# A change to a kernel

A Trainium2 kernel in raw Bass. Each change is traced through the code before it is run; then its result is given, and at the end why.

## The inputs

From the reference program:

~~~python
D_MODEL = 2048
BATCH = 1
SEQ = 256
DEPTH = 2
DEC_BATCH = 8
DEC_SEQ = 8
PAST_LEN = 256
PAGE_SIZE = 128
N_EVEN = (DEPTH + 1) // 2
N_ODD = DEPTH // 2
W_LRU = D_MODEL // 2
H_LRU = 16
BLK_LRU = W_LRU // H_LRU
CONV_LRU = 4
LRU_C = 8.0
H_ATT = 8
DV = (D_MODEL // 2) // H_ATT
DH = DV // 2
W_ATT = H_ATT * DV
W_IN_EVEN = 3 * W_ATT + 2 * W_LRU
W_OUT_EVEN = W_ATT + W_LRU
W_SC = D_MODEL
SC_CONV = 3
D_FF = 4 * D_MODEL
ROPE_THETA = 10000.0
RMS_EPS = 1e-6
Q_BLOCK = 128
NEG_INF = -1e30
kernel_name = "hybrid_rglru_diffattn_shortconv_decode_step"
~~~

The reference program's inputs, by name, type and shape:

~~~text
x_prompt: float32 [1, 256, 2048]
x_sample: float32 [8, 8, 2048]
cache_k: float32 [1, 20, 128, 8, 128]
cache_v: float32 [1, 20, 128, 8, 128]
state_lru_h: float32 [1, 8, 1024]
state_lru_conv: float32 [1, 8, 3, 1024]
state_sconv: float32 [1, 8, 2, 2048]
page_table: int32 [8, 2]
c_prompt: float32 [1, 2048]
c_sample: float32 [8, 2048]
norm_mix: float32 [2, 2048]
norm_mlp: float32 [2, 2048]
ada_mix_w: float32 [2, 2048, 6144]
ada_mix_b: float32 [2, 6144]
ada_mlp_w: float32 [2, 2048, 6144]
ada_mlp_b: float32 [2, 6144]
mlp_w1: float32 [2, 2048, 8192]
mlp_w2: float32 [2, 8192, 2048]
w_in_even: float32 [1, 2048, 5120]
w_out_even: float32 [1, 2048, 2048]
lru_conv_w: float32 [1, 4, 1024]
lru_conv_b: float32 [1, 1024]
lru_wa: float32 [1, 16, 64, 64]
lru_ba: float32 [1, 16, 64]
lru_wx: float32 [1, 16, 64, 64]
lru_bx: float32 [1, 16, 64]
lru_lam: float32 [1, 1024]
q_norm: float32 [1, 64]
k_norm: float32 [1, 64]
lambda_q1: float32 [1, 64]
lambda_k1: float32 [1, 64]
lambda_q2: float32 [1, 64]
lambda_k2: float32 [1, 64]
subln: float32 [1, 128]
w_in_odd: float32 [1, 2048, 6144]
sconv_w: float32 [1, 3, 2048]
w_out_odd: float32 [1, 2048, 2048]
~~~

## The kernel

This version passes the check below. Parts that the changes do not touch are left out, as marked.

~~~python
from contextlib import ExitStack, contextmanager
import numpy as np
import concourse.bass as bass
from concourse import mybir
F32 = mybir.dt.float32
F32R = mybir.dt.float32r
I32 = mybir.dt.int32
ALU = mybir.AluOpType
ACT = mybir.ActivationFunctionType
AX_X = mybir.AxisListType.X
P = 128
D = 2048
KT = D // P
SEQ, NB, DS = 256, 8, 8
TS = NB * DS
T = SEQ + TS
NC = 1 + NB
# ... lines 18 to 20 left out
FF = 8192
BLOCKS = FF // D
PAST, PAGE = 256, 128
PAGES = PAST // PAGE
# ... lines 25 to 34 stand in the diff
NEG = -1e30
GELU_C = 0.7978845608028654
ROW = {}
# ... lines 38 to 70 left out
    fold = np.zeros((P, NC))
# ... lines 72 to 92 left out
class Tally:
    def __init__(self):
        self.base, self.off = 0, 0
    @property
    def now(self):
        return self.base + self.off
    def up(self, n=1):
        self.off += n
        return self.now
@contextmanager
def looped(eng, lo, hi, per):
    if hi - lo == 1:
        yield lo
        return
    before = [(t, t.base, t.off) for t in per]
    with eng.Fori(lo, hi) as i:
        for t, base, off in before:
            t.base, t.off = base + i * per[t], off - lo * per[t]
        yield i
    for t, base, off in before:
        added = t.off - (off - lo * per[t])
        assert added == per[t], f"a turn adds {added}, not {per[t]}"
        t.base, t.off = base, off + (hi - lo) * per[t]
def trunk_kernel(nc, A, O):
    with ExitStack() as ctx:
# ... lines 118 to 124 left out
        def at(name, offset, shape, dt=F32):
            return nc.alloc_sbuf_tensor_at(name, shape, dt, offset=offset)
# ... lines 127 to 130 left out
        TILE = 4 * T
        xT = new("xT", [P, KT, T])
        RH = region(2 * KT * TILE)
        h_hi = at("h_hi", RH, [P, KT, T], F32R)
        h_lo = at("h_lo", RH + KT * TILE, [P, KT, T], F32R)
        RU = region(2 * KT * TILE)
        u_hi = at("u_hi", RU, [P, KT, T], F32R)
        u_lo = at("u_lo", RU + KT * TILE, [P, KT, T], F32R)
        raw = new("raw", [P, SLOTS, 4, COLS])
        RW = region(2 * 4 * SLOTS * 4 * COLS)
        w_hi = at("w_hi", RW, [P, SLOTS, 4, COLS], F32R)
# ... lines 142 to 148 stand in the diff
        rstd = new("rstd", [P, T])
        amp = new("amp", [P, KT, NC])
# ... lines 151 to 171 left out
        cs = new("cs", [P, KT, 32])
        ares = new("ares", [P, GCOLS])
# ... lines 174 to 216 left out
        srow_out = at("srow_out", RM, [18, D])
# ... lines 218 to 227 stand in the diff
            return aux[:, 0, SEQ * r:SEQ * r + SEQ]
# ... lines 229 to 235 left out
        def sems(text):
            out = [sem(n) for n in text.split()]
            assert not names & set(text.split())
            names.update(text.split())
            return out if len(out) > 1 else out[0]
# ... lines 241 to 243 left out
        pair_free = sems("pair_free")
        relu_out = sems("relu_out")
        wide_in = [sem(f"wide_in{s}") for s in range(WIDE)]
        first_in = [sem(f"first_in{s}") for s in range(FIRST)]
        first_used = sem("first_used")
        narrow_in = sem("narrow_in")
        wide_used, narrow_used = sems("wide_used narrow_used")
        amp_ready = sems("amp_ready")
        in_id, in_tab, in_far, in_c, in_rows = sems("in_id in_tab in_far in_c in_rows")
        in_x = [sem("in_x_first"), sem("in_x_second")]
        vec_steps = sems("vec_steps")
        setup_t, setup_e = sems("setup_t setup_e")
        x_even, x_odd, x_squared = sems("x_even x_odd x_squared")
# ... lines 257 to 263 stand in the diff
        u_val, u_hi_ready, u_ready = sems("u_val u_hi_ready u_ready")
        qk_sq, qk_ms, qk_log, qk_root, qk_norm, qk_rot, qk_ready = sems("qk_sq qk_ms qk_log qk_root qk_norm qk_rot qk_ready")
        tok_t, tok_ready = sems("tok_t tok_ready")
        p_score, p_max, p_exp, p_w, p_wT, p_pt, p_o, p_out = sems("p_score p_max p_exp p_w p_wT p_pt p_o p_out")
        tab_in = sems("tab_in")
# ... lines 269 to 283 left out
        def slab(W, row, col):
            def at_chunk(s):
                return W[row + 512 * s:row + 512 * (s + 1), bass.ds(col, COLS)].rearrange("(k p) n -> p k n", p=P)
            return at_chunk
        def ada_slab(W, k, col):
# ... lines 289 to 298 stand in the diff
        OPENING = [0, 4, 1, 5, 2, 6, 3, 7, 8, 9]
        BURSTS = [2, 2, 1, 1, 1, 1, 0, 0]
        @block.sync
        def _(sp):
            K, KW, KN = Tally(), Tally(), Tally()
            def load(src):
                slot = K.off % SLOTS
                if not (isinstance(K.now, int) and K.now < SLOTS):
                    sp.wait_ge(lo_ready, K.now - 3)
                sp.dma_start(raw[:, slot, :, :], src).then_inc(landed[slot], 16)
                K.up()
# ... lines 310 to 312 left out
            def ada_first(n):
                slot = n % FIRST
                if n >= FIRST:
# ... lines 316 to 327 stand in the diff
                    sp.wait_ge(narrow_used, KN.now)
                sp.dma_start(narrow[:, :, :], ada_burst(ADA[a], tiles[0], g * GCOLS)).then_inc(narrow_in, 16)
                KN.up()
            def turn_with_ada(src1, a, g, after):
                sources = [src1(s) for s in range(SLOTS)]
                if after is not None:
                    sources += [after(s) for s in range(SLOTS)]
                for n in range(4):
# ... lines 336 to 350 stand in the diff
                ada_first(n)
            load(opening[0])
# ... lines 353 to 366 left out
            for s in (2, 3):
                load(halves[0](s))
# ... lines 369 to 379 stand in the diff
            matrix(A["w_out_even"][0], 8, 2)
            def mlp_weights(layer):
                return A["mlp_w1"][layer], A["mlp_w2"][layer].rearrange("(b s k p) n -> b s p k n", b=BLOCKS, s=SLOTS, p=P)
            def inward(W2, b, j):
                return lambda s: W2[bass.ds(b, 1), s, :, :, bass.ds(j * COLS, COLS)].rearrange("o p k n -> p (o k) n")
            def feed_forward(layer, b):
                W1, W2 = mlp_weights(layer)
                with looped(sp, 0, KT // 2, {K: 4}) as j:
# ... lines 388 to 409 stand in the diff
                    load_quad(slab(A["w_in_odd"][0], 0, end + (part * D - COLS)))
# ... lines 411 to 414 left out
        def _(pool):
# ... lines 416 to 467 left out
                    store(O["y_s"], ytok[0:TS, 2, :])
# ... lines 469 to 475 stand in the diff
                for _ in range(n):
                    slot = K.off % SLOTS
                    act.wait_ge(landed[slot], (K.now - slot) * 4 + 16)
                    if not (isinstance(K.now, int) and K.now < SLOTS):
                        act.wait_ge(chunk_used, K.now - 3)
                    fn(w_hi[:, slot], raw[:, slot], ACT.Copy).then_inc(hi_ready, 1)
# ... lines 482 to 492 stand in the diff
                    act.wait_ge(fold_done, AG.now)
                fn(ares[:, :], acc, ACT.Copy).then_inc(ada_copied, 1)
                AG.up()
# ... lines 496 to 591 left out
                N[0] += 1
# ... lines 593 to 604 stand in the diff
                    act.wait_ge(u_val, U.now + 1)
# ... lines 606 to 631 stand in the diff
            root()
# ... lines 633 to 666 left out
            for i in range(4):
                split()
                act.wait_ge(g_poly, i + 1)
# ... lines 670 to 681 stand in the diff
# ... lines 682 to 693 left out
                if i != 8:
                    n = i if i < 8 else i - 1
                    tok, cols = (vtok, ktok)[n // 8], slice((n % 8) * P, (n % 8) * P + P)
# ... lines 697 to 704 stand in the diff
                    for k in range(4):
                        qb, n = k // 2, k % 2
                        part = p_s[:, h % 2, n, 0:P] if qb == 0 else p_s[:, h % 2, n, P:384]
# ... lines 708 to 710 left out
                if h >= 1:
# ... lines 712 to 714 left out
# ... lines 715 to 722 stand in the diff
# ... lines 723 to 725 left out
            for b in range(NB):
                act.wait_ge(s_max, b + 1)
# ... lines 728 to 735 stand in the diff
# ... lines 736 to 738 left out
            fn(small[:, 1, 12:16], small[:, 1, 8:12], ACT.Ln, scale=1.0 / DV, bias=C("eps")).then_inc(s_log, 1)
# ... lines 740 to 759 left out
# ... lines 760 to 766 stand in the diff
# ... lines 767 to 784 left out
# ... lines 785 to 791 stand in the diff
            with looped(act, 0, KT // 2, {K: 12, G: 3}) as j:
# ... lines 793 to 816 left out
        def _(dve):
            K, G, U, steps = Tally(), Tally(), Tally(), Tally()
            G.off = 2
            N = [0]
# ... lines 821 to 826 left out
            def split(n=4):
                for _ in range(n):
                    slot = K.off % SLOTS
                    dve.wait_ge(hi_ready, K.now + 1)
                    v.tensor_tensor(w_lo[:, slot], raw[:, slot], w_hi[:, slot].bitcast(F32), ALU.subtract
                                    ).then_inc(lo_ready, 1)
                    K.up()
# ... lines 834 to 856 left out
            def parameters():
# ... lines 858 to 863 left out
                step(v.tensor_scalar(hb[:, 1], vec[:, ROW["lru_bx"]:ROW["lru_bx"] + LT], 0.5, None, ALU.mult))
                step(v.tensor_scalar(subln[:, :], V("subln"), 1.0 - LAM_INIT, None, ALU.mult))
# ... lines 866 to 872 stand in the diff
                dve.wait_ge(fold_done, AG.now)
# ... lines 874 to 879 stand in the diff
                first, count = UNITS[u]
                if first >= 8:
                    dve.wait_ge(h_ready, H_READY[N[0]] + u - 1)
                v.tensor_tensor(tmp4[:, first // 4 % 2, first % 4:first % 4 + count], xT[:, first:first + count, :],
                                rstd[:, :].unsqueeze(1).broadcast_to([P, count, T]), ALU.mult).then_inc(h_scaled, 1)
# ... lines 885 to 982 left out
                step(v.scalar_tensor_tensor(lam[:, 1:2], C("second"), lam[:, 0:1], C("first"), ALU.mult, ALU.add))
# ... lines 984 to 1058 left out
            def last_pairs(n):
                split()
                residual(0, 12, n, squares=True)
                split(3)
# ... lines 1063 to 1085 stand in the diff
                        extra[n]()
                out0()
# ... lines 1088 to 1099 stand in the diff
                    v.tensor_tensor(mtmp[:, r], mtmp[:, r], mtmp[:, r], ALU.mult).then_inc(u_val, 1)
                    U.up()
# ... lines 1102 to 1120 stand in the diff
                            residual(0, i * 4, n)
                            split()
                            residual(1, i * 4 + 2, n)
                        split()
# ... lines 1125 to 1140 stand in the diff
                G.up()
            def conv_and_gelu(i):
                gate = pj[:, bass.ds(i * 2 + 24, 2), :]
# ... lines 1144 to 1204 left out
            dve.wait_ge(pair_free, G.now)
            v.tensor_copy(lstage[:, :, 0:3], xl_p[:, :, SEQ:SEQ + 3])
# ... lines 1207 to 1218 stand in the diff
            def qk_normed(i):
# ... lines 1220 to 1222 left out
            def qk_turned(i):
# ... lines 1224 to 1228 left out
                v.tensor_tensor(pj[:, qk_tile(i), :], a_t1[:, i % 2], a_t2[:, i % 2], ALU.add).then_inc(qk_ready, 1)
            for i in range(17):
                if i < 16:
# ... lines 1232 to 1239 stand in the diff
                if h >= 2:
# ... lines 1241 to 1263 left out
                ins.then_inc(p_w, 1)
# ... lines 1265 to 1274 stand in the diff
            step(v.memset(s_pt[:, :, :, :], 0.0))
# ... lines 1276 to 1289 left out
            for b in range(NB):
# ... lines 1291 to 1293 left out
                step(v.scalar_tensor_tensor(s_s[:, PAST:T], mm[:, 2, 0, PAST:T], SCALE, const[:, c0:c0 + TS],
# ... lines 1295 to 1308 stand in the diff
                now, before = 8 * (b % 4), 8 * ((b - 1) % 4)
                if b:
                    dve.wait_ge(s_o, b)
                    v.memset(s_pt[:, :, :, before:before + 8], 0.0)
# ... lines 1313 to 1319 stand in the diff
                            small[:, 1, 12:16].unsqueeze(2).broadcast_to([P, 4, P]), ALU.mult).then_inc(s_norm, 1)
            def low(n, turn):
                first = 4 * n if n < 2 else 16 + 4 * n
# ... lines 1323 to 1354 left out
            with looped(dve, 1, 3, {K: 8, G: 2, X: 2, SQ: 2, steps: 4}) as i:
                split()
                residual(0, i * 4, 0, squares=True)
                split()
# ... lines 1359 to 1365 stand in the diff
            with looped(dve, 0, KT // 2, {K: 12, G: 3, U: 1, steps: 5, Z: 1}) as j:
# ... lines 1367 to 1412 left out
        def _(pe):
            K, G, R, F, KF, KW, KN = Tally(), Tally(), Tally(), Tally(), Tally(), Tally(), Tally()
            N = [0]
            def mul(out, lhsT, rhs, first, last):
                return nc.tensor.matmul(out, lhsT, rhs, start=first, stop=last)
# ... lines 1418 to 1447 left out
            def ada_tile_in(k, w):
                strip = slice(32 * (k % 4), 32 * (k % 4) + 32)
                return mul(acc[strip, :], cs[:, k, :], w, k < 4, k >= KT - 4)
            def ada_first(count):
                for n in range(KF.now, KF.now + count):
                    slot, c = n % FIRST, n % 8
                    if c == 0 and n:
                        pe.wait_ge(ada_copied, F.now)
                    pe.wait_ge(first_in[slot], 16 * (n // FIRST + 1))
# ... lines 1457 to 1471 stand in the diff
                pe.wait_ge(narrow_in, KN.now * 16 + 16)
                for k in tiles:
                    ins = ada_tile_in(k, narrow[:, k % NARROW, :])
                ins.then_inc(narrow_used, 1)
                KN.up()
            def fold():
                if not (isinstance(F.now, int) and F.now == 0):
                    pe.wait_ge(mod_ready, F.now)
                F.up()
                pe.wait_ge(ada_copied, F.now)
# ... lines 1482 to 1487 stand in the diff
                pair(0, hi, lo, inputs, free[0], count, before=burst(0))
                pair(1, hi, lo, None, free[1]() if free[1] else None, count, before=burst(8),
                     between=after or (lambda s: fold() if s == 2 else None))
            def h_inputs(count):
                def wait(s, kk):
                    if s == 0 and kk < 3:
                        pe.wait_ge(h_ready, count + kk + 1)
                    elif kk == 0:
                        pe.wait_ge(h_ready, count + s + 3)
                return wait
# ... lines 1498 to 1603 left out
            for i in range(4):
# ... lines 1605 to 1615 stand in the diff
                if i < 16:
# ... lines 1617 to 1620 left out
                if i != 8:
# ... lines 1622 to 1627 left out
                    for tt in range(3):
                        rows = P if tt < 2 else TS
# ... lines 1630 to 1641 stand in the diff
                if h >= 2:
                    pe.wait_ge(p_max, h - 1)
                for n in range(2):
                    half = slice(DH * n, DH * n + DH)
                    mul(mm[:, h % 2, n, 0:P], pj[half, h, 0:P], pj[half, 8 + h, 0:P], True, True)
                    ins = mul(mm[:, h % 2, n, P:384], pj[half, h, P:SEQ], pj[half, 8 + h, 0:SEQ], True, True)
# ... lines 1648 to 1664 stand in the diff
                cols, out = slice(P * h, P * h + P), p_sum(r)
# ... lines 1666 to 1673 stand in the diff
# ... lines 1674 to 1690 left out
            for b in range(NB):
# ... lines 1692 to 1700 left out
                for a in range(2):
                    for j in range(4):
# ... lines 1703 to 1721 stand in the diff
                    for k in range(3):
                        rows = P if k < 2 else TS
                        keys = page[:, k, :] if k < 2 else vtok[0:TS, 2, :]
                        for j in range(4):
                            h = 4 * half + j
                            at_col = 256 * (b // 4) + P * half
                            ins = nc.tensor.matmul(aux[32 * j:32 * j + 32, 0, at_col:at_col + P], s_pt[0:rows, k, h, :],
# ... lines 1729 to 1737 stand in the diff
            ins.then_inc(s_back, 1)
# ... lines 1739 to 1760 left out
            for j in range(LT):
                bank = (mm[0:36, 2, 0, :], aux[0:36, 0, :])[j // 4]
# ... lines 1763 to 1796 stand in the diff
                    pair(r, h_hi, h_lo, inputs if r == 0 else None, (pair_free, G.now))
# ... lines 1798 to 1806 left out
            with looped(pe, 1, 4, {K: 8, G: 2}):
                pair(0, u_hi, u_lo)
# ... lines 1809 to 1815 stand in the diff
# ... lines 1816 to 1847 left out
~~~

## The check

Each version is built for the chip and then run in the instruction-level simulator with its race detector on. The run must end, and the outputs must be finite and agree with the reference within bounds. A version can fail by a data race, a semaphore race, a deadlock, NaN or inf, wrong values, a read of memory that it has not written, or a refusal by the build. The simulator fills memory that was never written with NaN and refuses most reads of bytes that still belong to an earlier tile.

## Change 1, to the kernel above

~~~diff
--- before.py
+++ after.py
@@ -25,10 +25,10 @@
 SLOTS = 4
 COLS = 256
 GCOLS = 512
-WIDE = 8
+WIDE = 4
 FIRST = 7
 NARROW = 4
-GROUPS = 3 * D // GCOLS
+PARTS = 3
 EPS = 1e-6
 LAM_INIT = 0.2
 SCALE = DH ** -0.5
@@ -142,7 +142,7 @@
         w_lo = at("w_lo", RW + 4 * SLOTS * 4 * COLS, [P, SLOTS, 4, COLS], F32R)
         narrow = new("narrow", [P, NARROW, GCOLS])
         wide_first = at("wide_first", RU + 8192, [P, FIRST - 2, 2, GCOLS])
-        wide_later = at("wide_later", RW, [P, WIDE, 2, GCOLS])
+        wide_later = at("wide_later", RW, [P, WIDE, D])
         const = new("const", [P, NCONST])
         vec = new("vec", [P, NVEC])
         mod = new("mod", [P, 4, 48, NC])
@@ -218,10 +218,12 @@
         mm = ctx.enter_context(nc.psum_tensor("mm", [P, 3, 2, 512], F32))
         aux = ctx.enter_context(nc.psum_tensor("aux", [P, 2, 512], F32))
         acc = aux[:, 1, :]
+        acc_gate = mm[:, 2, 1, :]
         folded = mm[:, 2, 1, 448:448 + 4 * NC]
         def first_slot(n):
             n %= FIRST
             return wide_first[:, n] if n < FIRST - 2 else narrow[:, 2 * n - 2 * (FIRST - 2):2 * n - 2 * (FIRST - 2) + 2, :]
+        narrow_row = narrow.rearrange("p k n -> p (k n)")
         def C(name, rows=P):
             return const[0:rows, COL[name][0]:COL[name][1]]
         def p_sum(r):
@@ -257,7 +259,7 @@
         c_tanh, cs_ready = sems("c_tanh cs_ready")
         lam_sum, lam_exp, lam_val, lam_mm = sems("lam_sum lam_exp lam_val lam_mm")
         sp_val, sp_fn = sems("sp_val sp_fn")
-        ada_copied, fold_done, mod_ready = sems("ada_copied fold_done mod_ready")
+        ada_copied, fold_done, ada_turned, mod_ready = sems("ada_copied fold_done ada_turned mod_ready")
         x_ready = sems("x_ready")
         sq_ready, sq_summed, norm_log, norm_root, h_scaled, h_prompt, h_val, h_hi_ready, h_ready = sems(
             "sq_ready sq_summed norm_log norm_root h_scaled h_prompt h_val h_hi_ready h_ready")
@@ -289,10 +291,12 @@
             return W[256 * k:256 * (k + 1), bass.ds(col, GCOLS)].rearrange("(k p) n -> p k n", p=P)
         def ada_burst(W, k, col):
             return W[P * k:P * (k + 4), bass.ds(col, GCOLS)].rearrange("(k p) n -> p k n", p=P)
+        def ada_rows(W, row, part):
+            return W[bass.ds(row, P), bass.ds(part * D, D)]
         ADA = [A["ada_mix_w"][0], A["ada_mlp_w"][0], A["ada_mix_w"][1], A["ada_mlp_w"][1]]
         ADA_B = [ROW["ada_mix_b"], ROW["ada_mlp_b"], ROW["ada_mix_b"] + 48, ROW["ada_mlp_b"] + 48]
         GAIN = [ROW["norm_mix"], ROW["norm_mlp"], ROW["norm_mix"] + KT, ROW["norm_mlp"] + KT]
-        MOD_READY = [8, 24, 48, 48]
+        MOD_READY = [8, 15, 21, 21]
         H_READY = [0, 10, 16, 22]
         UNITS = [(0, 1), (1, 1), (2, 2), (4, 4), (8, 4), (12, 4)]
         X_READY = [1, 9, 41, 49, 81]
@@ -316,12 +320,12 @@
                     sp.wait_ge(first_used, n - (FIRST - 1))
                 sp.dma_start(first_slot(n), ada_slab(ADA[0], n % 8, OPENING[n // 8] * GCOLS)
                              ).then_inc(first_in[slot], 16)
-            def ada_wide(a, g):
-                for k in range(8):
-                    slot = KW.off % WIDE
-                    if not (isinstance(KW.now, int) and KW.now < WIDE):
+            def ada_wide(a, part):
+                for n in range(KT):
+                    slot = KW.now % WIDE
+                    if KW.now >= WIDE:
                         sp.wait_ge(wide_used, KW.now - (WIDE - 1))
-                    sp.dma_start(wide_later[:, slot], ada_slab(ADA[a], k, g * GCOLS)).then_inc(wide_in[slot], 16)
+                    sp.dma_start(wide_later[:, slot], ada_rows(ADA[a], P * n, part)).then_inc(wide_in[slot], 16)
                     KW.up()
             def ada_narrow(a, g, tiles):
                 if not (isinstance(KN.now, int) and KN.now == 0):
@@ -336,15 +340,25 @@
                     ada_narrow(a, g, range(4 * n, 4 * n + 4))
                     for src in sources[2 * n:2 * n + 2]:
                         load(src)
+            def turn_with_part(src1, a, part, row, after):
+                sources = [src1(s) for s in range(SLOTS)]
+                if after is not None:
+                    sources += [after(s) for s in range(SLOTS)]
+                for n in range(4):
+                    sp.wait_ge(narrow_used, KN.now)
+                    sp.dma_start(narrow_row, ada_rows(ADA[a], row + P * n, part)).then_inc(narrow_in, 16)
+                    KN.up()
+                    for src in sources[2 * n:2 * n + 2]:
+                        load(src)
             def matrix(W, pairs, first=0):
                 with looped(sp, first, pairs, {K: 4}) as j:
                     load_quad(slab(W, 0, j * COLS))
             W_IN = A["w_in_even"][0]
-            def w_in_turns(first, last, a, g0, after):
+            def w_in_turns(first, last, a, part, after):
                 with looped(sp, first, last, {K: 8, KN: 4}) as j:
-                    turn_with_ada(slab(W_IN, 0, j * (2 * COLS) + COLS), a, j + (g0 - first),
-                                  slab(W_IN, 0, (j + 1) * (2 * COLS)))
-                turn_with_ada(slab(W_IN, 0, last * (2 * COLS) + COLS), a, last + (g0 - first), after)
+                    turn_with_part(slab(W_IN, 0, j * (2 * COLS) + COLS), a, part, j * (4 * P) - first * (4 * P),
+                                   slab(W_IN, 0, (j + 1) * (2 * COLS)))
+                turn_with_part(slab(W_IN, 0, last * (2 * COLS) + COLS), a, part, (last - first) * (4 * P), after)
             opening = [slab(W_IN, 0, j * COLS)(p) for p in range(4) for j in range(12, 20)]
             opening += [slab(W_IN, 0, 0)(p) for p in range(4)]
             for n in range(15):
@@ -369,11 +383,9 @@
             for s in (2, 3):
                 load(halves[1](s))
             sp.wait_ge(chunk_used, 80)
-            ada_wide(1, 4)
-            with looped(sp, 5, GROUPS, {KW: 8}) as g:
-                ada_wide(1, g)
-            with looped(sp, 0, 4, {KW: 8}) as g:
-                ada_wide(2, g)
+            ada_wide(1, 1)
+            ada_wide(1, 2)
+            ada_wide(2, 0)
             for half in halves:
                 for s in (0, 1):
                     load(half(s))
@@ -388,22 +400,22 @@
                     load_quad(slab(W1, 0, b * D + j * COLS))
                 with looped(sp, 0, KT // 2, {K: 4}) as j:
                     load_quad(inward(W2, b, j))
-            def feed_with_ada(b, a, g0, after):
+            def feed_with_ada(b, a, part, after):
                 W1, W2 = mlp_weights(0)
                 with looped(sp, 0, 3, {K: 8, KN: 4}) as j:
-                    turn_with_ada(slab(W1, 0, b * D + j * (2 * COLS) + COLS), a, g0 + j,
-                                  slab(W1, 0, b * D + (j + 1) * (2 * COLS)))
-                turn_with_ada(slab(W1, 0, b * D + 7 * COLS), a, g0 + 3, inward(W2, b, 0))
-                turn_with_ada(inward(W2, b, 1), 2, b + 4, inward(W2, b, 2))
+                    turn_with_part(slab(W1, 0, b * D + j * (2 * COLS) + COLS), a, part, j * (4 * P),
+                                   slab(W1, 0, b * D + (j + 1) * (2 * COLS)))
+                turn_with_part(slab(W1, 0, b * D + 7 * COLS), a, part, 12 * P, inward(W2, b, 0))
+                turn_with_part(inward(W2, b, 1), 2, 2, b * (4 * P), inward(W2, b, 2))
                 with looped(sp, 3, KT // 2, {K: 4}) as j:
                     load_quad(inward(W2, b, j))
                 if after is not None:
                     load_quad(slab(W1, 0, after))
             load_quad(slab(A["mlp_w1"][0], 0, 0))
-            feed_with_ada(0, 2, 8, D)
+            feed_with_ada(0, 2, 1, D)
             with looped(sp, 1, BLOCKS - 1, {K: 64, KN: 20}) as b:
-                feed_with_ada(b, 3, b * 4 - 4, (b + 1) * D)
-            feed_with_ada(3, 3, 8, None)
+                feed_with_ada(b, 3, b - 1, (b + 1) * D)
+            feed_with_ada(3, 3, 2, None)
             with looped(sp, 1, KT // 2 + 1, {K: 12}) as j:
                 end = sp.snap(j * COLS)
                 for part in (1, 2, 0):
@@ -469,7 +481,7 @@
             pool.wait_ge(stored, 16 * stores[0])
         @block.scalar
         def _(act):
-            K, G, U, AG, AF, AW, AN = Tally(), Tally(), Tally(), Tally(), Tally(), Tally(), Tally()
+            K, G, U, AG, AF, AN = Tally(), Tally(), Tally(), Tally(), Tally(), Tally()
             N = [0]
             fn = nc.scalar.activation
             def split(n=4):
@@ -482,11 +494,9 @@
                     K.up()
             def multiplied(ahead=4):
                 act.wait_ge(chunk_used, K.now - ahead)
-            def ada_out(wide=False, opening=False):
+            def ada_out(opening=False):
                 if opening:
                     act.wait_ge(first_used, AF.up(8))
-                elif wide:
-                    act.wait_ge(wide_used, AW.up(8))
                 else:
                     act.wait_ge(narrow_used, AN.up(4))
                 if not (isinstance(AG.now, int) and AG.now == 0):
@@ -593,12 +603,7 @@
             def rounds(n):
                 with looped(act, 0, n, {K: 4}):
                     split()
-            def turns_with_ada(n):
-                with looped(act, 0, n, {K: 8, AG: 1, AN: 4}):
-                    split(6)
-                    ada_out()
-                    split(2)
-            def mlp(last, groups=0):
+            def mlp(last):
                 def hidden(r, j, ahead=4):
                     multiplied(ahead)
                     fn(mtmp[:, r], mm[:, r, :, 0:T], ACT.Relu).then_inc(relu_out, 1)
@@ -606,26 +611,13 @@
                     fn(u_hi[:, bass.ds(j, 2), :], mtmp[:, r], ACT.Copy).then_inc(u_hi_ready, 1)
                     U.up()
                 def block_(ahead):
-                    if groups:
-                        with looped(act, 0, 4, {K: 8, U: 2, AG: 1, AN: 4}) as i:
-                            split()
-                            hidden(0, i * 4)
-                            split(2)
-                            ada_out()
-                            split(2)
-                            hidden(1, i * 4 + 2)
-                        split(6)
-                        ada_out()
-                        split(2)
-                        rounds(5 + ahead)
-                    else:
-                        with looped(act, 0, 4, {K: 8, U: 2}) as i:
-                            split()
-                            hidden(0, i * 4)
-                            split()
-                            hidden(1, i * 4 + 2)
-                        rounds(7 + ahead)
-                with looped(act, 0, BLOCKS - last, {K: 64, U: 8, AG: groups, AN: 4 * groups}):
+                    with looped(act, 0, 4, {K: 8, U: 2}) as i:
+                        split()
+                        hidden(0, i * 4)
+                        split()
+                        hidden(1, i * 4 + 2)
+                    rounds(7 + ahead)
+                with looped(act, 0, BLOCKS - last, {K: 64, U: 8}):
                     block_(1)
                 if last:
                     block_(0)
@@ -670,12 +662,11 @@
                 fn(g_tmp[:, :, :], g_tmp[:, :, :], ACT.Tanh, scale=GELU_C).then_inc(g_tanh, 1)
                 split(2)
                 gates(2 * i)
-                ada_out()
+                if i < 2:
+                    ada_out()
                 split(2)
                 gates(2 * i + 1)
-            turns_with_ada(1)
-            split()
-            ada_out()
+            rounds(3)
             nc.scalar.preload_act_table_set("natural_log_exp_and_others")
             act.wait_ge(pair_free, 46)
             for i in range(17):
@@ -697,8 +688,6 @@
                     act.wait_ge(tok_t, n + 1)
                     fn(tok[:, 0:2, cols], tok_bank(n)[:, 0:2 * P].rearrange("p (a f) -> p a f", a=2), ACT.Copy)
                     fn(tok[0:TS, 2, cols], tok_bank(n)[0:TS, 2 * P:3 * P], ACT.Copy).then_inc(tok_ready, 1)
-                if i % 4 == 3:
-                    ada_out(True)
             for h in range(H + 1):
                 if h < H:
                     act.wait_ge(p_max, h + 1)
@@ -715,8 +704,6 @@
                     fn(p_t[:, (h - 1) % 2], mm[:, 2, (h - 1) % 2, 0:384], ACT.Copy).then_inc(p_pt, 1)
                     act.wait_ge(p_o, h)
                     fn(pj[:, h - 1, 0:SEQ], p_sum((h - 1) % 2), ACT.Copy).then_inc(p_out, 1)
-                    if h % 2 == 0:
-                        ada_out(True)
             def s_keys(b):
                 act.wait_ge(s_kTt, 2 * b + 1)
                 if b:
@@ -728,8 +715,6 @@
                 fn(s_s[:, :], s_s[:, :], ACT.Exp, bias=small[:, 0, 8:9], accum_out=small[:, 0, 9:10]).then_inc(s_exp, 1)
                 if b + 1 < NB:
                     s_keys(b + 1)
-                if b % 2:
-                    ada_out(True)
             act.wait_ge(s_o, NB)
             for n in range(4):
                 ins = fn(s_kT[:, n // 2, P * (n % 2):P * (n % 2) + P], aux[:, 0, P * n:P * n + P], ACT.Square,
@@ -760,7 +745,7 @@
             squared(0)
             mixed(3)
             squared(1)
-            act.wait_ge(wide_used, 8 * 12)
+            act.wait_ge(wide_used, KT * 3)
             split(1)
             rooted(0)
             split(1)
@@ -785,7 +770,7 @@
             rounds(6)
             root()
             norm()
-            mlp(0, 5)
+            mlp(0)
             root()
             norm()
             G.off = 44 + 8 + 32
@@ -866,7 +851,7 @@
                 step(v.tensor_scalar(sp8[:, 0], L, -1.0, None, ALU.mult))
                 settle()
                 v.tensor_tensor(sp8[:, 1], sp8[:, 0], L, ALU.min).then_inc(sp_val, 1)
-            AG, X, R, SQ = Tally(), Tally(), Tally(), Tally()
+            AG, AT, X, R, SQ = Tally(), Tally(), Tally(), Tally(), Tally()
             X.off = 1
             def ada_bias(a, g):
                 AG.up()
@@ -874,6 +859,17 @@
                 bias = vec[:, bass.ds(g * 4 + ADA_B[a], 4)].unsqueeze(2).broadcast_to([P, 4, NC])
                 v.tensor_tensor(mod[:, a, bass.ds(g * 4, 4), :], folded.rearrange("p (t c) -> p t c", c=NC), bias,
                                 ALU.add).then_inc(mod_ready, 1)
+            def ada_part(a, part, bank, *done):
+                dve.wait_ge(*done)
+                dve.wait_ge(mod_ready, AG.now)
+                AG.up()
+                AT.up()
+                v.transpose(ares[:, :], bank).then_inc(ada_turned, 1)
+                dve.wait_ge(ada_turned, AT.now)
+                bias = vec[:, bass.ds(part * KT + ADA_B[a], KT)].unsqueeze(2).broadcast_to([P, KT, NC])
+                v.scalar_tensor_tensor(mod[:, a, bass.ds(part * KT, KT), :],
+                                       ares.rearrange("p (t c) -> p t c", c=32)[:, :, 0:NC], 0.5, bias, ALU.mult, ALU.add
+                                       ).then_inc(mod_ready, 1)
             def inverse_root():
                 dve.wait_ge(norm_root, N[0] + 1)
             def scaled(u):
@@ -1063,23 +1059,26 @@
                 dve.wait_ge(mod_ready, MOD_READY[N[0]])
                 amplitude()
                 residual(1, 14, n, ahead=3, squares="last")
-            def outward(n, squares=True, group=None):
+            def outward(n, squares=True, mid=None):
                 per = {K: 8, G: 2, X: 2, steps: 2}
                 if squares:
                     step(v.memset(sq_sum[:, :, :], 0.0))
                     settle()
                     per |= {SQ: 2, steps: 4}
-                if group is not None:
-                    turn_with_ada(lambda: residual(0, 0, n, squares=squares), lambda: residual(1, 2, n, squares=squares),
-                                  *group)
-                with looped(dve, 0 if group is None else 1, 3 if squares else 4, per) as i:
+                if mid is not None:
+                    split()
+                    residual(0, 0, n, squares=squares)
+                    mid()
+                    split()
+                    residual(1, 2, n, squares=squares)
+                with looped(dve, 0 if mid is None else 1, 3 if squares else 4, per) as i:
                     split()
                     residual(0, i * 4, n, squares=squares)
                     split()
                     residual(1, i * 4 + 2, n, squares=squares)
                 if squares:
                     last_pairs(n)
-            def turn_with_ada(out0, out1, a, g, extra=(), mid=None):
+            def turn_with_extra(out0, out1, extra=(), mid=None, late=None):
                 for n in range(4):
                     split(1)
                     if n < len(extra):
@@ -1088,12 +1087,13 @@
                 if mid is not None:
                     mid()
                 split(3)
-                ada_bias(a, g)
+                if late is not None:
+                    late()
                 split(1)
                 out1()
                 for f in extra[4:]:
                     f()
-            def mlp(n, last, groups=0):
+            def mlp(n, last, parts=False):
                 def hidden(r, j):
                     R.up()
                     dve.wait_ge(relu_out, R.now)
@@ -1102,19 +1102,20 @@
                     dve.wait_ge(u_hi_ready, U.now)
                     v.tensor_tensor(u_lo[:, bass.ds(j, 2), :], mtmp[:, r], u_hi[:, bass.ds(j, 2), :].bitcast(F32),
                                     ALU.subtract).then_inc(u_ready, 1)
-                def block_(ahead, group=None, squares=False, second=None):
-                    if group is not None:
-                        a, g0 = group
-                        with looped(dve, 0, 4, {K: 8, R: 2, U: 2, AG: 1}) as i:
-                            turn_with_ada(lambda: hidden(0, i * 4), lambda: hidden(1, i * 4 + 2), a, g0 + i)
-                    else:
-                        with looped(dve, 0, 4, {K: 8, R: 2, U: 2}) as i:
-                            split()
-                            hidden(0, i * 4)
-                            split()
-                            hidden(1, i * 4 + 2)
+                def block_(ahead, part=None, squares=False, gate=False):
+                    with looped(dve, 0, 4, {K: 8, R: 2, U: 2}) as i:
+                        split()
+                        hidden(0, i * 4)
+                        split()
+                        hidden(1, i * 4 + 2)
+                    if part is not None:
+                        NU.up(16)
+                        ada_part(*part, acc, narrow_used, NU.now)
+                        NU.up(4)
                     if ahead:
-                        outward(n, squares, second)
+                        outward(n, squares)
+                        if gate:
+                            ada_part(2, 2, acc_gate, narrow_used, NU.now)
                     else:
                         with looped(dve, 0, 3, {K: 8, G: 2, X: 2, steps: 2}) as i:
                             split()
@@ -1125,16 +1126,18 @@
                         residual(0, 12, n)
                         residual(1, 14, n, ahead=0)
                 per = {G: 8, R: 8, U: 8, X: 8, steps: 8}
-                if groups:
-                    block_(1, (2, 8), second=(2, 4))
-                    with looped(dve, 1, BLOCKS - 1, {K: 64, AG: 5, **per}) as b:
-                        block_(1, (3, b * 4 - 4), second=(2, b + 4))
-                    block_(1, (3, 8), squares=True, second=(2, 7))
+                if parts:
+                    NU.up(24)
+                    block_(1, (2, 1))
+                    with looped(dve, 1, BLOCKS - 1, {K: 64, AG: 1, AT: 1, NU: 20, **per}) as b:
+                        block_(1, (3, b - 1))
+                    block_(1, (3, 2), squares=True, gate=True)
                 else:
                     with looped(dve, 0, BLOCKS - last, {K: 64, **per}):
                         block_(1)
                     if last:
                         block_(0)
+            NU = Tally()
             def project(r, j, ahead=4):
                 multiplied(ahead)
                 v.tensor_copy(pj[:, bass.ds(j, 2), :], mm[:, r, :, 0:T]).then_inc(pair_free, 1)
@@ -1207,12 +1210,12 @@
             step(v.tensor_copy(lstage[:, :, 3:27].rearrange("p t (b k) -> p t b k", k=3), xl_s[:, :, :, DS:DS + 3]))
             settle()
             for i in range(5):
-                a, g = (0, 10 + i) if i < 2 else (1, i - 2)
-                turn_with_ada(lambda: project(0, 4 * i), lambda: project(1, 4 * i + 2), a, g,
-                              conv_and_gelu(i) if i < 4 else (), (lambda: recurrence(i - 1)) if i else None)
+                turn_with_extra(lambda: project(0, 4 * i), lambda: project(1, 4 * i + 2),
+                                conv_and_gelu(i) if i < 4 else (), (lambda: recurrence(i - 1)) if i else None,
+                                (lambda: ada_bias(0, 10 + i)) if i < 2 else None)
             split()
             project(0, 20)
-            ada_bias(1, 3)
+            ada_part(1, 0, acc, narrow_used, 24)
             project(1, 22, 0)
             dve.wait_ge(pair_free, G.now)
             dve.wait_ge(in_far, 16)
@@ -1232,8 +1235,6 @@
                     qk_normed(i)
                 if i >= 1:
                     qk_turned(i - 1)
-                if i % 4 == 0 and i:
-                    ada_bias(1, 3 + i // 4)
             def p_scores(h):
                 r = h % 2
                 dve.wait_ge(p_score, h + 1)
@@ -1265,10 +1266,10 @@
             for h in range(H + 1):
                 if h < H:
                     p_scores(h)
+                if h == 0:
+                    ada_part(1, 1, acc, wide_used, KT)
                 if h >= 1:
                     p_weights(h - 1)
-                    if h % 2 == 0:
-                        ada_bias(1, 7 + h // 2)
             dve.wait_ge(p_o, H)
             step(v.memset(s_q[:, :, :], 0.0))
             dve.wait_ge(stored, 64)
@@ -1295,14 +1296,14 @@
                                             ALU.mult, ALU.add))
                 settle()
                 v.tensor_reduce(small[:, 0, 8:9], s_s[:, :], AX_X, ALU.max, negate=True).then_inc(s_max, 1)
+                if b == 0:
+                    ada_part(1, 2, acc, wide_used, 2 * KT)
                 dve.wait_ge(s_exp, b + 1)
                 step(v.reciprocal(small[:, 0, 10:11], small[:, 0, 9:10]))
                 settle()
                 step(v.tensor_tensor(small[:, 0, 11:12], small[:, 0, 10:11], lam[:, 1:2], ALU.mult))
                 settle()
                 v.tensor_scalar(s_s[:, :], s_s[:, :], small[:, 0, 11:12], None, ALU.mult).then_inc(s_w, 1)
-                if b and b % 2 == 0:
-                    ada_bias(2, b // 2 - 1)
                 if b + 1 < NB:
                     s_keys(b + 1)
                 dve.wait_ge(s_wT, b + 1)
@@ -1313,7 +1314,7 @@
                 v.tensor_copy(s_pt[:, 0:2, :, now:now + 8], mm[:, 2, 0, 0:P].rearrange("p (a h q) -> p a h q", a=2, h=H))
                 v.tensor_copy(s_pt[0:TS, 2, :, now:now + 8], mm[0:TS, 2, 0, P:P + 64].rearrange("p (h q) -> p h q", h=H)
                               ).then_inc(s_pte, 1)
-            ada_bias(2, NB // 2 - 1)
+            ada_part(2, 0, acc, wide_used, 3 * KT)
             dve.wait_ge(s_root, 1)
             v.tensor_tensor(s_kT[:, 2:4, :].rearrange("p a (n d) -> p (a n) d", n=2),
                             aux[:, 0, :].rearrange("p (n d) -> p n d", n=4),
@@ -1359,7 +1360,7 @@
                 residual(1, i * 4 + 2, 0, squares=True)
             last_pairs(0)
             norm()
-            mlp(1, 0, 5)
+            mlp(1, 0, True)
             step(v.memset(c_p[:, :, 0:2], 0.0))
             norm()
             Z = Tally()
@@ -1457,15 +1458,23 @@
                     ada_tile_in(2 * c, first_slot(n)[:, 0, :])
                     ada_tile_in(2 * c + 1, first_slot(n)[:, 1, :]).then_inc(first_used, 1)
                 KF.up(count)
-            def ada(chunks):
-                for c in chunks:
-                    slot = KW.off % WIDE
-                    if c == 0:
-                        pe.wait_ge(ada_copied, F.now)
-                    pe.wait_ge(wide_in[slot], (KW.now - slot) * 2 + 16)
-                    ada_tile_in(2 * c, wide_later[:, slot, 0, :])
-                    ada_tile_in(2 * c + 1, wide_later[:, slot, 1, :]).then_inc(wide_used, 1)
-                    KW.up()
+            def part_tile(bank, k, row):
+                cols = row.rearrange("p (t s i) -> p s t i", s=4, i=32)
+                for n in range(4):
+                    strip = slice(32 * n, 32 * n + 32)
+                    ins = mul(bank[strip, :].rearrange("p (t i) -> p t i", i=32), cs[:, k, :], cols[:, n], k == 0, k == KT - 1)
+                return ins
+            def ada_wide():
+                slot, k = KW.now % WIDE, KW.now % KT
+                if k == 0:
+                    pe.wait_ge(ada_turned, KW.now // KT + 1)
+                pe.wait_ge(wide_in[slot], 16 * (KW.now // WIDE + 1))
+                part_tile(acc, k, wide_later[:, slot]).then_inc(wide_used, 1)
+                KW.up()
+            def ada_part(bank, k):
+                pe.wait_ge(narrow_in, KN.now * 16 + 16)
+                part_tile(bank, k, narrow_row).then_inc(narrow_used, 1)
+                KN.up()
             def ada_narrow(tiles):
                 if tiles[0] == 0 and not (isinstance(F.now, int) and F.now == 0):
                     pe.wait_ge(ada_copied, F.now)
@@ -1482,6 +1491,11 @@
                 for t in range(4):
                     ins = mul(folded[:, NC * t:NC * t + NC], ares[:, P * t:P * t + P], C("fold"), True, True)
                 ins.then_inc(fold_done, 1)
+            def turn_with_part(hi, lo, bank, first, inputs=None, free=(None, None), count=G, after=None):
+                def burst(first):
+                    return lambda s: ada_part(bank, first + s // 2) if s % 2 == 0 else None
+                pair(0, hi, lo, inputs, free[0], count, before=burst(first))
+                pair(1, hi, lo, None, free[1]() if free[1] else None, count, before=burst(first + 2), between=after)
             def turn_with_ada(hi, lo, inputs=None, free=(None, None), count=G, after=None):
                 def burst(first):
                     return lambda s: ada_narrow(range(first + 2 * s, first + 2 * s + 4)) if s % 2 == 0 else None
@@ -1605,11 +1619,16 @@
                 def after(s):
                     if s in (1, 3):
                         gates(2 * i + s // 2)
-                    if s == 2:
+                    if s == 2 and i < 2:
                         fold()
-                turn_with_ada(h_hi, h_lo, after=after)
-            turn_with_ada(h_hi, h_lo)
-            turn_with_ada(h_hi, h_lo)
+                if i < 2:
+                    turn_with_ada(h_hi, h_lo, after=after)
+                else:
+                    if i == 2:
+                        pe.wait_ge(ada_copied, F.now)
+                    turn_with_part(h_hi, h_lo, acc, 4 * (i - 2), after=after)
+            turn_with_part(h_hi, h_lo, acc, 8)
+            turn_with_part(h_hi, h_lo, acc, 12)
             pe.wait_ge(l_tr, LT)
             pe.wait_ge(pair_free, 46)
             for i in range(17):
@@ -1630,12 +1649,10 @@
                         ins = turn(tok_bank(n)[0:rows, P * tt:P * tt + P], pj[:, tile, P * tt:P * tt + rows])
                     ins.then_inc(tok_t, 1)
                 if i < 16:
-                    ada(range(2 * (i % 4), 2 * (i % 4) + 2))
+                    ada_wide()
                 if i >= 1:
                     pe.wait_ge(qk_norm, i)
                     mul(mm[:, 0, (i - 1) % 2, 0:T], C("rot"), a_qn[:, (i - 1) % 2], True, True).then_inc(qk_rot, 1)
-                if i < 16 and i % 4 == 3:
-                    fold()
             pe.wait_ge(qk_ready, 16)
             pe.wait_ge(tok_ready, 16)
             def p_scores(h):
@@ -1648,17 +1665,14 @@
                 ins.then_inc(p_score, 1)
             def p_values(h):
                 r = h % 2
-                ada(range(4 * r, 4 * r + 2))
+                ada_wide()
                 pe.wait_ge(p_w, h + 1)
                 if h >= 2:
                     pe.wait_ge(p_pt, h - 1)
-                if r:
-                    pe.wait_ge(mod_ready, F.now)
                 for k in range(3):
                     ins = turn(mm[:, 2, r, P * k:P * k + P], p_s[:, r, 0, P * k:P * k + P])
                 ins.then_inc(p_wT, 1)
-                chunks = range(4 * r, 4 * r + 4)
-                ada(chunks[2:])
+                ada_wide()
                 pe.wait_ge(p_pt, h + 1)
                 if h >= 1:
                     pe.wait_ge(p_out, h)
@@ -1666,8 +1680,6 @@
                 mul(out[:, 0:P], vtok[:, 0, cols], p_t[:, r, 0:P], True, True)
                 mul(out[:, P:SEQ], vtok[:, 0, cols], p_t[:, r, P:2 * P], True, False)
                 mul(out[:, P:SEQ], vtok[:, 1, cols], p_t[:, r, 2 * P:384], False, True).then_inc(p_o, 1)
-                if r:
-                    fold()
             p_scores(0)
             p_scores(1)
             for h in range(H):
@@ -1703,19 +1715,15 @@
                         h = 2 * j + a
                         ins = mul(mm[32 * j:32 * j + 32, 2, 0, PAST:T], s_q[:, h, :], pj[:, 8 + h, SEQ:T], a == 0, a == 1)
                 ins.then_inc(s_score, 1)
-                if b and b % 2 == 0:
-                    fold()
-                chunks = range(4 * (b % 2), 4 * (b % 2) + 4)
-                ada(chunks[0:1])
                 if b + 1 < NB:
                     s_keys(b + 1)
-                ada(chunks[1:2])
+                ada_wide()
                 pe.wait_ge(s_w, b + 1)
                 for k in range(3):
                     rows, at_col = P if k < 2 else TS, 64 * k
                     ins = mul(mm[0:rows, 2, 0, at_col:at_col + 64], s_s[:, P * k:P * k + rows], C("comb"), True, True)
                 ins.then_inc(s_wT, 1)
-                ada(chunks[2:3])
+                ada_wide()
                 pe.wait_ge(s_pte, b + 1)
                 pe.wait_ge(values_in[b % 2], 32 * (b // 2 + 1))
                 for half in range(2):
@@ -1729,9 +1737,6 @@
                                                    keys[:, P * h:P * h + P], start=b == half == k == 0,
                                                    stop=b == NB - 1 and k == 2, skip_group_check=True)
                 ins.then_inc(s_o, 1)
-                ada(chunks[3:4])
-            fold()
-            pe.wait_ge(mod_ready, F.now)
             pe.wait_ge(s_norm, 1)
             for n in range(4):
                 ins = turn(mm[:, 2, 0, P * n:P * n + P], s_kT[:, 2 + n // 2, P * (n % 2):P * (n % 2) + P])
@@ -1763,34 +1768,41 @@
                 ins = turn(bank[:, P * (j % 4):P * (j % 4) + P], lstage[:, j, :])
             ins.then_inc(l_rowT, 1)
             pairs(6, h_hi, h_lo)
-            def mlp(count, u0, groups=0):
-                with looped(pe, 0, BLOCKS, {K: 64, G: 8, R: 8, UB: 8, F: groups, KN: 4 * groups}):
-                    if groups:
-                        turn_with_ada(h_hi, h_lo, h_inputs(count), ((pair_free, G.now + 1), lambda: (pair_free, G.now + 2)), R)
-                        with looped(pe, 1, 4, {K: 8, R: 2, F: 1, KN: 4}):
-                            turn_with_ada(h_hi, h_lo, None, ((relu_out, R.now - 1), lambda: (relu_out, R.now - 1)), R)
-                    else:
-                        pair(0, h_hi, h_lo, h_inputs(count), (pair_free, G.now + 1), R)
-                        pair(1, h_hi, h_lo, None, (pair_free, G.now + 2), R)
-                        with looped(pe, 1, 4, {K: 8, R: 2}):
-                            for r in range(2):
-                                pair(r, h_hi, h_lo, None, (relu_out, R.now - 1), R)
-                    base, off = UB.base, UB.off
-                    UB.up(8)
-                    u_inputs = lambda s, kk: pe.wait_ge(u_ready, base + (off + 2 * s + 2)) if kk == 0 else None
-                    if groups:
-                        relu = R.now
-                        turn_with_ada(u_hi, u_lo, u_inputs, ((relu_out, relu - 1), lambda: (relu_out, relu)))
-                    else:
-                        pair(0, u_hi, u_lo, u_inputs, (relu_out, R.now - 1))
-                        pair(1, u_hi, u_lo, None, (relu_out, R.now))
+            def u_block():
+                base, off = UB.base, UB.off
+                UB.up(8)
+                return lambda s, kk: pe.wait_ge(u_ready, base + (off + 2 * s + 2)) if kk == 0 else None
+            def mlp_with_parts(count):
+                for b in range(BLOCKS):
+                    pe.wait_ge(ada_turned, b + 4)
+                    turn_with_part(h_hi, h_lo, acc, 0, h_inputs(count),
+                                   ((pair_free, G.now + 1), lambda: (pair_free, G.now + 2)), R)
+                    for i in range(1, 4):
+                        turn_with_part(h_hi, h_lo, acc, 4 * i, None,
+                                       ((relu_out, R.now - 1), lambda: (relu_out, R.now - 1)), R)
+                    relu = R.now
+                    turn_with_part(u_hi, u_lo, acc_gate, 4 * b, u_block(),
+                                   ((relu_out, relu - 1), lambda: (relu_out, relu)))
+                    with looped(pe, 1, 4, {K: 8, G: 2}):
+                        for r in range(2):
+                            pair(r, u_hi, u_lo)
+            def mlp(count):
+                with looped(pe, 0, BLOCKS, {K: 64, G: 8, R: 8, UB: 8}):
+                    pair(0, h_hi, h_lo, h_inputs(count), (pair_free, G.now + 1), R)
+                    pair(1, h_hi, h_lo, None, (pair_free, G.now + 2), R)
+                    with looped(pe, 1, 4, {K: 8, R: 2}):
+                        for r in range(2):
+                            pair(r, h_hi, h_lo, None, (relu_out, R.now - 1), R)
+                    u_inputs = u_block()
+                    pair(0, u_hi, u_lo, u_inputs, (relu_out, R.now - 1))
+                    pair(1, u_hi, u_lo, None, (relu_out, R.now))
                     with looped(pe, 1, 4, {K: 8, G: 2}):
                         for r in range(2):
                             pair(r, u_hi, u_lo)
             UB = Tally()
             pe.wait_ge(l_row, 1)
             norm()
-            mlp(10, 0, 5)
+            mlp_with_parts(10)
             norm()
             def three(inputs=None):
                 for r in range(3):
@@ -1809,7 +1821,7 @@
                 pair(1, u_hi, u_lo)
             UB.off = 40
             norm()
-            mlp(22, 40)
+            mlp(22)
             pe.wait_ge(x_ready, X_READY[4])
             for n in range(12):
                 tt, k = n // 4, n % 4
~~~

### Trace

1. The diff in order.
- Constants: `WIDE = 4`, and `PARTS` replaces `GROUPS`.
- `wide_later` becomes `[P, WIDE, D]` at `RW`. New views are `acc_gate = mm[:, 2, 1, :]` and `narrow_row`. New semaphore is `ada_turned`.
- `MOD_READY` goes from `[8, 24, 48, 48]` to `[8, 15, 21, 21]`.
- SP: `ada_wide(a, part)` loads 16 row tiles per part; `turn_with_part`, `w_in_turns` and `feed_with_ada` load row tiles into `narrow_row`.
- ACT: the copies of `acc` into `ares` remain only for layer 0's mixer; the wide wait becomes `KT * 3`.
- DVE: `ada_part` transposes a bank into `ares` and adds the bias into `mod`; it is placed after the projections, in the prompt attention, in the decode attention and in the first MLP. `outward` loses its group, and the gate part comes after `outward`.
- PE: `part_tile`, `ada_wide`, `ada_part`, `turn_with_part` and `mlp_with_parts` are new; the later folds go.

2. Is the new wide layout within its bytes? Old: 8 * 2 * 512 * 4 = 32768 bytes per partition. New: 4 * 2048 * 4 = 32768. `RW` is 2*4*4*4*256 = 32768. `narrow_row` covers 4 * 512 = 2048 floats. No growth.

3. Are the operands legal and the mapping right? `row` is [P, 2048] split (t s i) with t=16, s=4, i=32. `cols[:, n]` is [P, 16, 32], 512 columns, one bank. The output strip is partitions 32n to 32n+31, `lhsT` is `cs[:, k, :]`, 32 columns. Each strip is its own quadrant, so `start` at k==0 in each clears only its own bits; the Trainium skill (PSUM) puts the zero region at bank × written quadrants. Partition 32n+c, column 32t+i holds feature 128t+32n+i for condition c. A 32×32 block transpose moves it to partition 32n+i, column 32t+c, which is feature 128t+p. The `[:, :, 0:NC]` slice picks the nine conditions. The 0.5 stands for what the fold matrix presumably carries; its values are left out.

4. Narrow counts. Groups 10 and 11 of `a=0` use 4 tiles each: 8. Part (1,0) adds 16 by `acc, 4 * (i - 2)` for i=2,3 and 8, 12. That totals 24, and DVE waits `narrow_used, 24`. It matches. In the MLP, `NU.up(24)`, then 16 gives 40, then 4 gives 44 for the gate tiles, then 60 for block 1, and 104 after block 3. PE adds 20 per block: 24 + 80 = 104. It matches. The calls of `w_in_turns` are left out, and nothing is inferred from them.

5. Can `acc` be overwritten before it is read? For part (1,0), PE waits `ada_copied, F.now` at i == 2, so ACT has read the last group. After it, `ada_wide` with k == 0 waits `ada_turned` 1, 2, 3 at KW = 0, 16, 32. DVE gives 1 by (1,0), 2 by (1,1), 3 by (1,2). The MLP waits `b + 4`: 4 from (2,0), then 5, 6, 7 from (2,1), (3,0), (3,1). All are raised by the transpose itself, a completion increment. `ares` reuse is held by `dve.wait_ge(mod_ready, AG.now)`.

6. Do the wide waits cross? PE issues 16 `ada_wide` in the q/k loop, so `wide_used` reaches 16 = KT. DVE waits it after `p_scores(0)`, for which PE has already issued both score groups. `p_values` adds 2 per head: 32 by the end. At b=0 of decode PE issues the score matmuls before `ada_wide()`, and DVE's `ada_part(1, 2, ...)` comes after `s_max`, needing only 32. Sixteen more tiles give 48 for (2,0) and for ACT's `KT * 3`. Slots: `wide_in` waits 16*(KW//4+1), at KW=0: 16, at 5: 32, at 47: 192. SP refills slot 0 at KW=4 after `wide_used` 1. No crossing appears.

7. Is `acc_gate` disturbed over the MLP? The blocks use `mm[:, 0]` and `mm[:, 1]` for pairs, and the visible users of `mm[:, 2, 1]` are the folds and prompt attention, all earlier. Tiles go 4*b to 4*b+3, so k==0 starts in block 0 and k==15 is the last in block 3. Which bank the norm's sum of squares takes is in left-out lines.

8. Count `mod_ready` against the new table. Layer 0's mixer gives 12 (groups 0 to 11); the old table agrees, since 24 = 12 + 12. Then (1,0)=13, (1,1)=14, (1,2)=15, (2,0)=16. `last_pairs(0)` after the first output matrix uses `MOD_READY[1]` = 15 with 16 present: passes.

9. In the MLP of layer 0: block 0 raises 17 by (2,1); block 1 raises 18 by (3,0); block 2 raises 19 by (3,1); block 3 raises 20 by (3,2). The gate part (2,2) would raise 21. Where does block 3 wait? `block_(1, (3, 2), squares=True, gate=True)` runs `outward(n, squares)` first, and only then `if gate: ada_part(2, 2, acc_gate, ...)`. With `squares` true, `outward` ends in `last_pairs(n)`, which holds `dve.wait_ge(mod_ready, MOD_READY[N[0]])`.

10. Which entry is read there? Four norms exist, and `H_READY = [0, 10, 16, 22]` matches PE's `mlp_with_parts(10)` and `mlp(22)` as norms 1 and 3. The MLP of layer 0 follows norm 1, so `N[0]` is 2 and the entry is 21. In the old code that entry was 48, met because the last group came by `second=(2, 7)` at the start of `outward`: 28 + 20 = 48 before `last_pairs`. Now only 20 increments have been issued.

11. Could anything else raise it to 21? The printed increments of `mod_ready` are in `ada_bias` and `ada_part`, both on DVE. DVE is in order, and the 21st is queued behind the wait. PE finishing `acc_gate` does not help. The wait never passes; ACT then lacks the squares, and PE stalls at the next norm's inputs.

12. Weighing: the layout, transposition, slots and narrow counts hold. The wait for 21 inside `last_pairs`, ahead of the instruction that makes it 21, stops VectorE on every schedule. The bank of the norm sum is only an unseen possibility. The forecast is a hang at the end of the first MLP.

Verdict before the run: it deadlocks (chance of passing: 4 in 100).

### Result

The version deadlocked.

~~~text
DeadlockException: Deadlock detected!
simulate(): machine quiescent with 16 timeline(s) still parked — deadlock:
  Core 0: DVE waits for an instruction of its own.
  The program has branches, so an instruction said to be still to come may never run.
  Core 0: DVE is stuck at I-6009 (TensorScalarPtr, kernel.py:884): mod_ready (Sem149) is 20 and must be >= 21. DVE I-6024 (TensorScalarPtr, kernel.py:870) would add 1, but comes 10 instructions after this wait, on the same engine.
  Core 0: SP is stuck at I-18909 (FusedRegOps, just before kernel.py:312): lo_ready (Sem105) is 371 and must be >= 372. DVE I-6063 (TensorTensor, kernel.py:816) would add 1, but comes 32 instructions after I-6009, where DVE is stuck; 64 more instructions would add to it.
  Core 0: PL is stuck at I-2118 (DMACopy, kernel.py:430): st_row (Sem222) is 0 and must be >= 1. ACT I-3365 (Activation, kernel.py:790) would add 1, but comes 78 instructions after I-3207, where ACT is stuck.
  Core 0: PE is stuck at I-16661 (Matmult, kernel.py:1418): sq_re
~~~

## Trying a fix

Steps 9 to 11 found this. DVE I-6009 is the wait inside `last_pairs` for `mod_ready` >= 21; the count is 20, and I-6024, ten instructions later on DVE, is the gate part's increment. The SP, PL and PE lines follow, PE's being cut.

~~~diff
--- before.py
+++ after.py
@@ -1060,5 +1060,5 @@
                 amplitude()
                 residual(1, 14, n, ahead=3, squares="last")
-            def outward(n, squares=True, mid=None):
+            def outward(n, squares=True, mid=None, late=None):
                 per = {K: 8, G: 2, X: 2, steps: 2}
                 if squares:
@@ -1077,4 +1077,6 @@
                     split()
                     residual(1, i * 4 + 2, n, squares=squares)
+                if late is not None:
+                    late()
                 if squares:
                     last_pairs(n)
@@ -1114,7 +1116,5 @@
                         NU.up(4)
                     if ahead:
-                        outward(n, squares)
-                        if gate:
-                            ada_part(2, 2, acc_gate, narrow_used, NU.now)
+                        outward(n, squares, late=(lambda: ada_part(2, 2, acc_gate, narrow_used, NU.now)) if gate else None)
                     else:
                         with looped(dve, 0, 3, {K: 8, G: 2, X: 2, steps: 2}) as i:
~~~

The gate part now raises `mod_ready` to 21 before `last_pairs` waits. Its wait, `narrow_used` >= 104, is met by PE's first two outward pairs, whose chunks DVE has already split, so no new cycle appears. Tallies keep their totals, and `acc_gate` is read before the next norm. The risk is a later fault that the deadlock hid, in left-out users of `ares`, `mod` or the bank; it leaves a pass likely, not certain. Chance of passing: 80 in 100.

The patched version passed the check.

The patched version passes the simulator's check and was not run on a chip. The patch cures the fault: the increment for gate part (2,2) precedes the wait, which is unchanged. It gives up only the gate part's place after the last pairs. The part could also follow `residual(1, 2, n, squares=squares)` of the first turn. `mid` is left without a printed caller. The pass does not show how each left-out user of `ares` is ordered.

## Why change 1 failed

An in-order engine that waits for a count passes only if enough increments come from other engines or from its own earlier instructions. The rule comes from the code and the message; the Trainium skill's TensorE page calls VectorE's queue strict FIFO, so a chip would hang too. The old `outward` ran its group's `turn_with_ada` before its loop and `last_pairs`, which kept the increment ahead of the wait.

The trace in hindsight. The forecast was right, and steps 9 to 11 decided it. Step 4 has one false phrase, "use 4 tiles each": each group takes 16 tiles in 4 bursts, and `narrow_used` rises once per burst, so the sum of 8 stands. Step 1 places the first `ada_part` "after the projections", but `ada_part(1, 0, acc, narrow_used, 24)` stands before the last one, `project(1, 22, 0)`. Step 7's "all earlier" passes over `three`, whose `for r in range(3)` has a pair with index 2; it comes after the next norm, so the point about the first MLP is not touched. In step 10 "`N[0]` is 2" rests on left-out lines; entries 2 and 3 are both 21, so the message does not separate them. Step 3's "presumably" about the fold matrix is a guess, and step 7 leaves the norm bank open. The patched version kept the layout and counts of steps 2 to 6, which supports them in the simulator only.

To carry over. When a change moves or removes an increment of a counted semaphore, or alters a value that is awaited, count the increments from other engines and those issued before each wait on the same in-order engine, and check that what the moved producer waits for does not need work queued behind it.
